# A change to a kernel

A Trainium2 kernel in raw Bass. Each change is traced through the code before it is run; then its result is given, and at the end why.

## The inputs

From the reference program:

~~~python
D_MODEL = 1024
BATCH = 1
SEQ = 256
DEPTH = 1
DEC_BATCH = 8
DEC_SEQ = 8
PAST_LEN = 1024
PAGE_SIZE = 128
HEAD_DIM = 64
CONV_WIDTH = D_MODEL // 4
CONV_GROUPS = CONV_WIDTH // HEAD_DIM
FOX_HEADS = (3 * D_MODEL // 8) // HEAD_DIM
MOBA_HEADS = (3 * D_MODEL // 8) // HEAD_DIM
FOX_WIDTH = FOX_HEADS * HEAD_DIM
MOBA_WIDTH = MOBA_HEADS * HEAD_DIM
MIX_WIDTH = CONV_WIDTH + FOX_WIDTH + MOBA_WIDTH
SHORT_CONV_W = 3
FFN_CONV_W = 3
D_FF = 2816
MOBA_BLOCK = 256
MOBA_TOPK = 3
Q_BLOCK = 128
LN_EPS = 1e-5
DN_ALPHA = (2 * DEPTH) ** 0.25
DN_BETA = (8 * DEPTH) ** -0.25
ATTN_SCALE = HEAD_DIM ** -0.5
IN_SIZES = (CONV_WIDTH, CONV_WIDTH, CONV_WIDTH,
            FOX_WIDTH, FOX_WIDTH, FOX_WIDTH, FOX_HEADS,
            MOBA_WIDTH, MOBA_WIDTH, MOBA_WIDTH)
N_IN = sum(IN_SIZES)
kernel_name = "hymba_conv_fox_moba_decoder_step"
~~~

The reference program's inputs, by name, type and shape:

~~~text
x_prompt: float32 [1, 256, 1024]
x_sample: float32 [8, 8, 1024]
cache_fox_k: float32 [1, 80, 128, 6, 64]
cache_fox_v: float32 [1, 80, 128, 6, 64]
cache_fox_logf: float32 [1, 80, 128, 6]
cache_moba_k: float32 [1, 80, 128, 6, 64]
cache_moba_v: float32 [1, 80, 128, 6, 64]
state_conv: float32 [1, 8, 2, 256]
state_ffn: float32 [1, 8, 2, 5632]
page_table: int32 [8, 8]
c_prompt: float32 [1, 1024]
c_sample: float32 [8, 1024]
w_ada: float32 [1, 1024, 6144]
b_ada: float32 [1, 6144]
w_in: float32 [1, 1024, 3078]
b_f: float32 [1, 6]
conv_w: float32 [1, 3, 256]
w_o: float32 [1, 1024, 1024]
ln1_g: float32 [1, 1024]
ln1_b: float32 [1, 1024]
w_up: float32 [1, 1024, 5632]
ffn_conv_w: float32 [1, 3, 5632]
ffn_conv_b: float32 [1, 5632]
w_down: float32 [1, 2816, 1024]
ln2_g: float32 [1, 1024]
ln2_b: float32 [1, 1024]
~~~

## The kernel

This version passes the check below. Parts that the changes do not touch are left out, as marked.

~~~python
from contextlib import ExitStack
import numpy as np
import concourse.bass as bass
from concourse import mybir
F32 = mybir.dt.float32
F32R = mybir.dt.float32r
I32 = mybir.dt.int32
ALU = mybir.AluOpType
ACT = mybir.ActivationFunctionType
AX = mybir.AxisListType
P = 128
D = 1024
KD = D // P
TP, SEQS, TS = 256, 8, 8
TSA = SEQS * TS
TOK = TP + TSA
HEADS, HD = 6, 64
AW = HEADS * HD
# ... lines 19 to 24 left out
FT = DFF // P
# ... lines 26 to 42 left out
CB, CC, CX, FQ, FK, FV, MQ, MK, MV = 0, 2, 4, 6, 9, 12, 15, 18, 21
N_PROJ = 24
# ... lines 45 to 54 left out
C_RANK = C_SCAN + TOK
# ... lines 56 to 58 left out
def constants():
# ... lines 60 to 90 left out
    c[:, C_SCAN:C_SCAN + TOK] = 1
    c[:, C_SCAN] = 0
    c[:, C_SCAN + TP:C_SCAN + TOK:TS] = 0
    c[:, C_RANK:C_RANK + NBLK] = 1 + np.arange(NBLK)
    return c.astype(np.float32)
class Chain:
    def __init__(self, eng, sem):
        self.eng, self.sem, self.start, self.turn, self.per, self.k = eng, sem, 0, 0, 0, 0
    def link(self, instruction):
        self.k += 1
        instruction.then_inc(self.sem, 1)
        self.eng.wait_ge(self.sem, self.turn * self.per + (self.start + self.k))
# ... lines 103 to 149 left out
def build(nc, a, o):
    ctx = ExitStack()
    with ctx:
        sem = lambda n: ctx.enter_context(nc.semaphore(n))
# ... lines 154 to 169 left out
        wff_h = sb("w_forget_hi", [P, KD, HEADS], F32R)
        wff_l = sb("w_forget_lo", [P, KD, HEADS], F32R)
        b_f = sb("b_forget", [HEADS, 1])
# ... lines 173 to 182 left out
        ncum = sb("minus_8_cum", [HEADS, TOK])
        lf_out = sb("logf_tokens", [P, 3, HEADS])
        H = region(2 * KD * TOK * 4)
        h_h = sb("h_hi", [P, KD, TOK], F32R, at=H)
        h_l = sb("h_lo", [P, KD, TOK], F32R, at=H + KD * TOK * 4)
        c_rows = sb("c_rows", [9, D], at=H + 8192)
        c_silu = sb("c_silu", [9, D], at=H + 12288)
        probs = sb("probs", [P, PAST + TSA], at=H)
        probs_t = sb("probs_t", [P, PAGES + 1, P], at=H + 4352)
        v_tok = sb("v_tok", [P, 2, 3, AW], at=H + 4352 + 4608)
        c_suffix = sb("c_suffix", [P, BP, P], at=H + 4352 + 4608 + 9216)
        y_t = sb("y_t", [P, KD, TOK], at=H)
        ff_last_t = sb("ff_last_t", [P, 44, 32], at=H + KD * TOK * 4)
        T = region(12096)
        bias_r = sb("bias_rows", [P, PAST + TSA], at=T)
        lf_rows = sb("lf_rows", [SEQS * PAGES, PAGE * HEADS], at=T)
        state_raw = sb("state_raw", [P, 46, 32], at=T + 4352)
        qblk = [sb(f"q_blocks{i}", [P, 2, 3, 64], at=T + 4352 + 1536 * i) for i in range(2)]
        y_row = sb("y_row", [P, AW], at=T + 7424)
        forget = sb("forget", [HEADS, 4, TOK], at=T + 4352)
        ext = [sb(f"ext{i}", [P, 2, 338], at=T + 2720 * i) for i in range(2)]
        acc2 = [sb(f"acc{i}", [P, 2, 336], at=T + (5440, 9408)[i]) for i in range(2)]
        ln_waste = sb("ln_squares", [P, D], at=T)
        act_f = sb("act_f", [P, TOK], at=T + 8128)
        R = region(8 * CHB)
        raw = [sb(f"raw{i}", [P, KD * CH], at=R + CHB * i) for i in range(4)]
        ln_scaled = sb("ln1_b_scaled", [P, 2, D], at=R)
        w_h = [sb(f"w_hi{i}", [P, KD * CH], F32R, at=R + CHB * (4 + i)) for i in range(2)]
        w_l = [sb(f"w_lo{i}", [P, KD * CH], F32R, at=R + CHB * (6 + i)) for i in range(2)]
        k_pages = [sb(f"k_pages{i}", [P, PAGES, AW], at=R + 2 * CHB + PAGES * AW * 4 * i) for i in range(2)]
        k_t = sb("k_t", [P, 2, PAIRS, PAST], at=R + 5 * CHB)
        XS = N_PROJ * TOK * 4
        X = region(56320)
        proj = sb("proj", [P, N_PROJ, TOK], at=X)
        v_pages = sb("v_pages", [P, 2, PAGES, AW], at=X + XS)
        k_tok = sb("k_tok", [P, 2, 3, AW], at=X + XS)
        lf_sum = sb("lf_sum", [P, 2, SEQS, 64], at=X + XS + 9216 + 5632)
        u_ext = sb("u_ext", [P, 2, 338], at=X + XS + 9216)
        u_acc = sb("u_acc", [P, 2, 336], at=X + XS + 9216 + 2816)
        rows = sb("rows", [P, 3, D], at=X + 24576)
        c_t = sb("silu_c_t", [P, KD * 9], at=X + 24576 + 12288)
        ln_rows = sb("ln_rows", [P, 3, D], at=X)
        ln_g = sb("ln1_g_row", [P, D], at=X + CC * TOK * 4)
        ln_gb1 = sb("ln1_g_b", [P, 2, D], at=X + XS)
        act_h = sb("act_hi", [P, FT, TOK], F32R, at=X)
        act_l = sb("act_lo", [P, FT, TOK], F32R, at=X + FT * TOK * 4)
        M = X + 56320 - 16384
        region(32768)
        mods = sb("mods", [P, 6, 2, D], at=M)
        ff_last = sb("ff_last", [P, 44, 32], at=M + 16384)
        ln_gb2 = sb("ln2_g_b", [P, 2, D], at=M + 16384 + 5632)
        SH_A, SC_A, GT_A, SH_F, SC_F, GT_F = range(6)
# ... lines 235 to 241 stand in the diff
            sem(n) for n in ("const_in", "tables_in", "x_in", "c_in", "small_in"))
        bias_in = [sem(f"bias_in{i}") for i in range(4)]
        bias_zeroed, state_zeroed, state_in, lf_in = sem("bias_zeroed"), sem("state_zeroed"), sem("state_in"), sem("lf_in")
        raw_in = [sem(f"raw_in{i}") for i in range(4)]
        hi_made, lo_made, w_used = sem("hi_made"), sem("lo_made"), sem("w_used")
        silu_made, ct_ready, ct_copied, ch_hi, ch_lo = (
            sem(n) for n in ("silu_made", "ct_ready", "ct_copied", "ch_hi", "ch_lo"))
        ada_made, ex_ready, mods_made, x_scaled = (
            sem(n) for n in ("ada_made", "ex_ready", "mods_made", "x_scaled"))
        rows_made, ht_ready, hh_made, hl_made = (sem(n) for n in ("rows_made", "ht_ready", "hh_made", "hl_made"))
        tile_ready, tile_moved = sem("tile_ready"), sem("tile_moved")
        wff_hi, wff_lo, ff_ready, absz_made, softplus_made, logf_made, cum_made = (
            sem(n) for n in ("wff_hi", "wff_lo", "ff_ready", "absz_made", "softplus_made", "logf_made", "cum_made"))
        tok_ready, toka_moved, tokv_moved, lft_ready, lfsum_zeroed, lfsum_made, suffix_ready, suffix_made = (
            sem(n) for n in ("tok_ready", "toka_moved", "tokv_moved", "lft_ready", "lfsum_zeroed", "lfsum_made", "suffix_ready",
                             "suffix_made"))
        logft_ready, logft_moved, convlast_made = sem("logft_ready"), sem("logft_moved"), sem("convlast_made")
        kv_stored, stored = sem("kv_stored"), sem("stored")
        ps_ready, pnb_made, pexp_made, pnorm_made, ppt_ready, ppt_moved, py_ready, py_moved = (
            sem(n) for n in ("ps_ready", "pnb_made", "pexp_made", "pnorm_made", "ppt_ready", "ppt_moved", "py_ready",
                             "py_moved"))
        newbias_zeroed, newbias_made, q_built, bias_built = (
            sem(n) for n in ("newbias_zeroed", "newbias_made", "q_built", "bias_built"))
        k_in = [sem(f"k_in{i}") for i in range(2)]
        v_in = [sem(f"v_in{i}") for i in range(4)]
        v_read, s_ready, stats_made, exp_made, inv_made = (
            sem(n) for n in ("v_read", "s_ready", "stats_made", "exp_made", "inv_made"))
        t_ready, moved_a, moved_v, pv_ready, yrow_made, yt_ready, yt_moved = (
            sem(n) for n in ("t_ready", "moved_a", "moved_v", "pv_ready", "yrow_made", "yt_ready", "yt_moved"))
        mixh_made, mixl_made = sem("mixh_made"), sem("mixl_made")
        outa_moved, outv_moved, back_ready = (
            sem(n) for n in ("outa_moved", "outv_moved", "back_ready"))
        ln_in, res_made, std_made, stat_made, normed, gain_made, scaled = (
            sem(n) for n in ("ln_in", "res_made", "std_made", "stat_made", "normed", "gain_made", "scaled"))
        g_b_in, gb_step, gb_made, final_made = (sem(n) for n in ("g_b_in", "gb_step", "gb_made", "final_made"))
        row0_made = sem("row0_made")
        eps_set = sem("eps_set")
        fflast_zeroed, tap_made, gate_made, actf_made, acth_made, actl_made, last_kept, fflast_made = (
            sem(n) for n in ("fflast_zeroed", "tap_made", "gate_made", "actf_made", "acth_made", "actl_made",
                             "last_kept", "fflast_made"))
        dve_step, pool_step, act_step, act_link, dve_misc = (
            sem(n) for n in ("dve_step", "pool_step", "act_step", "act_link", "dve_misc"))
        ext_moved, past_in, conv_made = sem("ext_moved"), sem("past_in"), sem("conv_made")
        w_ada, w_in, w_o, w_up, w_down = (a[n].rearrange("l r c -> (l r) c").rearrange("(k p) c -> p k c", p=P)
                                          for n in ("w_ada", "w_in", "w_o", "w_up", "w_down"))
        in_at = [P * t + (HEADS if t >= 15 else 0) for t in range(N_PROJ)]
# ... lines 288 to 297 left out
        def _(sp):
# ... lines 299 to 331 left out
            for j in range(N_IN):
# ... lines 333 to 337 left out
                if j == 0:
                    sp.dma_start(b_f[:, :], a["b_f"].rearrange("l h -> h l")).then_inc(small_in, 16)
# ... lines 340 to 369 left out
            def store_new():
                sp.wait_ge(toka_moved, 6)
                sp.wait_ge(tokv_moved, 6)
                for src, kind, po, so in ((v_tok, 0, "fv_p", "fv_s"), (v_tok, 1, "mv_p", "mv_s"),
                                             (k_tok, 0, "fk_p", "fk_s"), (k_tok, 1, "mk_p", "mk_s")):
# ... lines 375 to 378 left out
                sp.wait_ge(logft_moved, 1)
# ... lines 380 to 382 left out
            def store_conv():
                sp.wait_ge(convlast_made, 1)
                for g in range(4):
                    for at, n, dst in ((0, 16, o["conv_s"]), (16, 2, o["conv_p"])):
                        sp.dma_start(dst.rearrange("l b r (t g j) -> g (l b r) t j", g=4, j=32)[g],
# ... lines 388 to 440 left out
            for g in range(4):
                for at, n, dst in ((0, 16, o["ffn_s"]), (16, 2, o["ffn_p"])):
                    sp.dma_start(dst.rearrange("l b r (t g j) -> g (l b r) t j", g=4, j=32)[g],
# ... lines 444 to 454 left out
        def _(pe):
            mm = pe.matmul
            def product(out, lhs, rhs, start, stop):
                mm(out, lhs[0], rhs[0], start=start, stop=False)
                mm(out, lhs[0], rhs[1], start=False, stop=False)
                return mm(out, lhs[1], rhs[0], start=False, stop=stop)
# ... lines 461 to 466 left out
            def ada(d):
# ... lines 468 to 470 left out
                for half, w in enumerate(hi_lo(c)):
# ... lines 472 to 482 left out
                t.then_inc(ex_ready, 1)
            def block_to_features(b):
                pe.wait_ge(rows_made, b + 1)
                after(pe, hl_made, b - 1)
                for kk in range(2):
                    k = 2 * b + kk
                    for tt in range(3):
                        t = pe.transpose(ps[:, 4 + k % 4, tt * P:tt * P + NT[tt]],
                                         rows[0:NT[tt], tt, k * P:k * P + P], ident[0:NT[tt], 0:NT[tt]])
                t.then_inc(ht_ready, 1)
            for d in ADA1:
                ada(d)
                if d.a:
                    spread(ADA1[d.a - 1])
                if d.a % 2 and d.a >= 5:
                    block_to_features((d.a - 5) // 2)
            spread(ADA1[-1])
            block_to_features(BLK - 2)
            block_to_features(BLK - 1)
            def to_features():
                for tt in range(3):
                    if tt:
                        pe.wait_ge(rows_made, BLK + tt)
                    else:
                        pe.wait_ge(row0_made, 1)
                    for half in range(2):
                        for k in range(4):
                            kk = 4 * half + k
                            t = pe.transpose(ps[:, 2 * tt + half, k * P:k * P + NT[tt]],
                                             ln_rows[0:NT[tt], tt, kk * P:kk * P + P], ident[0:NT[tt], 0:NT[tt]])
                        t.then_inc(ht_ready, 1)
            h = (h_h, h_l)
            def product_tiles(c, bank, count_before):
                hi, lo = hi_lo(c)
                for m in range(2):
                    after(pe, tile_moved, c.j * 2 + (count_before + m - 7))
                    for k in range(KD):
                        t = product(ps[:, bank + m, 0:TOK], [w[:, k, m * P:m * P + P] for w in (hi, lo)],
                                    [x[:, k, :] for x in h], k == 0, k == KD - 1)
                    t.then_inc(w_used if m else tile_ready, 1)
            pe.wait_ge(hl_made, BLK)
            def in_step(c):
                pe.wait_ge(lo_made, c.n + 1)
                product_tiles(c, 2 * c.raw, 0)
            ring(pe, AT_IN, N_IN, in_step)
            pe.wait_ge(tile_moved, N_PROJ - 2)
            pe.wait_ge(lf_in, 16 * SEQS * PAGES)
# ... lines 530 to 547 stand in the diff
                out = ps[:, 3, bp * P:bp * P + P]
                flat = [lf_sum[:, n, 2 * bp:2 * bp + 2, :].rearrange("p b c -> p (b c)") for n in range(2)]
                mm(out, flat[0], const[:, C_TRI:C_TRI + P], start=True, stop=False)
                t = mm(out, flat[1], const[:, C_ONES:C_ONES + P], start=False, stop=True)
            t.then_inc(suffix_ready, 1)
            pe.wait_ge(logf_made, 1)
            for tt in range(3):
                t = pe.transpose(ps[0:NT[tt], 2, 8 * tt:8 * tt + HEADS], forget[:, 1, tt * P:tt * P + NT[tt]],
                                 ident[0:HEADS, 0:HEADS])
            t.then_inc(logft_ready, 1)
# ... lines 558 to 565 stand in the diff
                r = slice(HD * (hh % 2), HD * (hh % 2) + HD)
                for qt, at in ((0, 0), (1, P)):
                    keys = P * (qt + 1)
                    out = ps[:, n % 2, at:at + keys]
                    t = mm(out, proj[r, q + hh // 2, qt * P:qt * P + P], proj[r, k + hh // 2, 0:keys],
                           start=True, stop=kind == 1)
                    if kind == 0:
                        t = mm(out, const[0:HEADS, C_IDENT + hh:C_IDENT + hh + 1].to_broadcast([HEADS, P]),
                               ncum[:, 0:keys], start=False, stop=True)
                t.then_inc(ps_ready, 1)
            def with_ada(chunks):
                for i in chunks:
                    ada(ADA2[i])
                    if i:
                        spread(ADA2[i - 1])
            prompt_scores(0)
            prompt_scores(1)
# ... lines 583 to 588 stand in the diff
                for b, at in enumerate((0, P, 2 * P)):
                    t = pe.transpose(ps[:, 2 + n % 2, b * P:b * P + P], probs[:, base + at:base + at + P], ident)
                t.then_inc(ppt_ready, 1)
                if n + 2 < 2 * HEADS:
                    prompt_scores(n + 2)
                with_ada(WITH_HEAD[n][1:])
                pe.wait_ge(ppt_moved, n + 1)
                if hh % 2 == 0:
                    after(pe, py_moved, n // 2 - 1)
                bank, r = 4 + 3 * ((n // 2) % 2), HD * (hh % 2)
                pt = probs_t[:, 3 * (n % 2):3 * (n % 2) + 3, :]
                mm(ps[r:r + HD, bank, 0:TP], v_tok[:, kind, 0, HD * hh:HD * hh + HD],
                   pt[:, 0:2, :].rearrange("p a b -> p (a b)"), start=True, stop=True)
                t = mm(ps[r:r + HD, bank, P:TP], v_tok[:, kind, 1, HD * hh:HD * hh + HD], pt[:, 2, :],
                       start=False, stop=True, skip_group_check=True)
                if hh % 2:
                    t.then_inc(py_ready, 1)
            def move_free(stage, position):
                if position >= 3 and stage is not None:
                    e = EVACS[position - 3]
                    pe.wait_ge(moved_a if e == "A" else moved_v, evacs(stage, position - 3, e))
                elif stage is not None:
                    for e, s in (("A", moved_a), ("V", moved_v)):
                        pe.wait_ge(s, stage * PER[e] + BEFORE[e])
            def first_free(position):
                if position >= 3:
                    e = EVACS[position - 3]
                    pe.wait_ge(moved_a if e == "A" else moved_v, EVACS[:position - 2].count(e))
            def transpose_k(stage, u):
                position = 0
                for par in range(2):
                    pe.wait_ge(k_in[par], u * (16 * PAGES) + 16 * PAGES)
                    for p in range(PAIRS):
                        for half in range(2):
                            if stage is None:
                                first_free(position)
                            else:
                                move_free(stage, position)
                            for g in range(4):
                                t = pe.transpose(ps[:, 3 + position % 3, g * P:g * P + P],
                                                 k_pages[par][:, 4 * half + g, p * P:p * P + P], ident)
                            t.then_inc(t_ready, 1)
                            position += 1
            def scores(bp, kind, u):
                pe.wait_ge(q_built, u + 1)
                if kind == 0:
                    pe.wait_ge(bias_built, bp + 1)
                pe.wait_ge(moved_a, u * PER["A"] + BEFORE["A"])
                pe.wait_ge(moved_v, u * PER["V"] + BEFORE["V"])
                knew = (FK, MK)[kind]
                q = qblk[kind][:, :, :, :].rearrange("p a b c -> p (a b c)")
                for c in range(3):
                    for p in range(PAIRS):
                        for par in range(2):
                            out = ps[64 * par:64 * par + 64, c, 0:512 if c < 2 else TSA]
                            keys = k_t[:, par, p, c * 512:c * 512 + 512] if c < 2 else proj[:, knew + p, TP:TOK]
# ... lines 645 to 666 left out
            def values(stage, kind, u, last):
# ... lines 668 to 675 left out
                for page in range(PAGES):
                    if page % 2 == 0:
                        pe.wait_ge(v_in[page // 2], u * 64 + 64)
                    for par in range(2):
                        t = mm(ps[64 * par:64 * par + 64, 6, 0:AW], probs_t[:, page, 64 * par:64 * par + 64],
# ... lines 681 to 683 left out
                for par in range(2):
                    t = mm(ps[64 * par:64 * par + 64, 6, 0:AW], probs_t[0:TSA, PAGES, 64 * par:64 * par + 64],
                           v_tok[0:TSA, kind, 2, :], start=False, stop=True)
# ... lines 687 to 715 left out
            def project_step(c, x, k_of, start, stop):
# ... lines 717 to 719 left out
                for kk in range(2):
                    for m in range(KD):
                        at = kk * D + m * P
                        t = product(ps[:, m, 0:TOK], [w[c.slot][:, at:at + P] for w in (w_h, w_l)],
# ... lines 724 to 726 left out
            def back_to_tokens(n):
                pe.wait_ge(outa_moved, 4 * n + 4)
                pe.wait_ge(outv_moved, 4 * n + 4)
                for tt in range(3):
                    for k in range(KD):
                        t = pe.transpose(ps[0:NT[tt], 2 * tt + k // 4, (k % 4) * P:(k % 4) * P + P],
                                         y_t[:, k, tt * P:tt * P + NT[tt]], ident)
# ... lines 734 to 741 left out
            def up_step(c):
                pe.wait_ge(lo_made, c.n + 1)
                product_tiles(c, 2 * c.raw, N_PROJ)
            ring(pe, AT_UP, N_UP, up_step)
            pe.wait_ge(tile_moved, N_PROJ + 2 * N_UP)
# ... lines 747 to 757 left out
        def _(act):
            cp = ACT.Copy
            do = act.activation
            link = Chain(act, act_link).link
# ... lines 762 to 771 left out
                act.wait_ge(ex_ready, d.a + 1)
                do(mods[:, d.part, :, d.block * CH:d.block * CH + CH],
                   ps[:, d.spread_bank, :].rearrange("p (a c) -> p a c", a=2), cp,
                   bias=0.0 if d.part in (SH_A, SH_F) else 1.0).then_inc(mods_made, 1)
            def block_hi(b):
                act.wait_ge(ht_ready, b + 1)
                do(h_h[:, 2 * b:2 * b + 2, :], ps[:, 4 + 2 * b % 4:6 + 2 * b % 4, 0:TOK], cp).then_inc(hh_made, 1)
            for d in ADA1:
                round_hi(d.chunk, KD * CH)
                if d.a >= 3:
                    ada_mods(ADA1[d.a - 3])
                if d.a == 7:
                    block_hi(0)
            ada_mods(ADA1[-3])
            ada_mods(ADA1[-2])
            block_hi(1)
            ada_mods(ADA1[-1])
            block_hi(BLK - 2)
            round_hi(Chunk(AT_IN, 0, 0), KD * CH)
            block_hi(BLK - 1)
            def features_hi():
                for tt in range(3):
                    for half in range(2):
                        act.wait_ge(ht_ready, BLK + 2 * tt + half + 1)
                        do(h_h[:, 4 * half:4 * half + 4, tt * P:tt * P + NT[tt]],
                           ps[:, 2 * tt + half, :].rearrange("p (k t) -> p k t", k=4)[:, :, 0:NT[tt]],
                           cp).then_inc(hh_made, 1)
            act.wait_ge(small_in, 48)
            do(wff_h[:, :, :], wff[:, :, :], cp).then_inc(wff_hi, 1)
            def move_tiles(c, bank):
                for m in range(2):
                    act.wait_ge(w_used if m else tile_ready, c.n + 1 if m else c.j + 1)
                    do(proj[:, bass.ds(c.j * 2 + m, 1), :].rearrange("p o t -> p (o t)"),
                       ps[:, bank + m, 0:TOK], cp).then_inc(tile_moved, 1)
            some = SEQS * PAGES // 2 // (N_IN - 4)
            for j in range(1, N_IN):
                c = Chunk(AT_IN, j // 4, j % 4)
                round_hi(c, KD * CH)
                for n in range(some * (j - 4), some * (j - 3)) if j >= 4 else ():
                    load_logf(act, SEQS * PAGES // 2 + n)
                move_tiles(c.before(), 2 * c.before().raw)
            last = Chunk(AT_IN, N_IN // 4 - 1, 3)
            move_tiles(last, 2 * last.raw)
            round_hi(ADA2[0].chunk, KD * CH)
            def take_tokens(n):
                act.wait_ge(tok_ready, n + 1)
                dst, kind, tt = token_tiles[n]
# ... lines 819 to 829 stand in the diff
                after(act, ppt_ready, n - 1)
                for qt, at, w in ((0, 0, P), (1, P, TP)):
                    t = do(probs[:, 384 * (n % 2) + at:384 * (n % 2) + at + w], ps[:, n % 2, at:at + w], ACT.Exp,
                           bias=p_nb[:, n, qt:qt + 1], scale=SCALE, accum_out=p_sum[:, n, qt:qt + 1])
                t.then_inc(pexp_made, 1)
            def next_hi(chunks):
                for i in chunks:
                    if i + 1 < N_ADA2:
                        round_hi(ADA2[i + 1].chunk, KD * CH)
            prompt_exp(0)
            for n in range(2 * HEADS):
                next_hi(WITH_HEAD[n][:1])
                if n + 1 < 2 * HEADS:
                    prompt_exp(n + 1)
                act.wait_ge(ppt_ready, n + 1)
                do(probs_t[:, 3 * (n % 2):3 * (n % 2) + 3, :],
                   ps[:, 2 + n % 2, 0:384].rearrange("p (b q) -> p b q", b=3), cp).then_inc(ppt_moved, 1)
                next_hi(WITH_HEAD[n][1:])
                for i in WITH_HEAD[n]:
                    if i:
                        ada_mods(ADA2[i - 1])
                if n % 2:
                    act.wait_ge(py_ready, n // 2 + 1)
                    q = (FQ, MQ)[n // HEADS] + (n % HEADS) // 2
                    do(proj[:, q, 0:TP], ps[:, 4 + 3 * ((n // 2) % 2), 0:TP], cp).then_inc(py_moved, 1)
            def move(position, stage_ready):
                act.wait_ge(t_ready, stage_ready)
                bank = 3 + position % 3
                if position < 12:
                    par, p, half = position // 6, position % 6 // 2, position % 2
                    do(k_t[:, par, p, 512 * half:512 * half + 512], ps[:, bank, :], cp).then_inc(moved_a, 1)
                else:
                    g = 4 * (position - 12)
                    do(probs_t[:, g:g + 4, :], ps[:, bank, :].rearrange("p (g r) -> p g r", g=4), cp)\
                        .then_inc(moved_a, 1)
            ada_mods(ADA2[-1])
            for position in range(12):
                if EVACS[position] == "A":
                    move(position, position + 1)
            def unit_exp(kind, u):
                act.wait_ge(stats_made, u + 1)
                do(probs[:, :], probs[:, :] if kind else psf[:, 0:PAST + TSA], ACT.Exp, bias=u_nb[:, 0:1], scale=SCALE,
                   accum_out=u_sum[:, 0:1]).then_inc(exp_made, 1)
            def unit(kind, u, last):
                base = u * 15 + (12 + 1)
                if not last:
                    for position in range(6):
# ... lines 877 to 887 left out
                do(y_row[:, :], ps[:, 6, 0:AW], cp, scale=u_inv[:, 0:1]).then_inc(yrow_made, 1)
# ... lines 889 to 900 left out
            def move_out(n):
                act.wait_ge(w_used, (AT_UP, AT_DOWN + N_DOWN)[n])
                for m in range(0, KD, 2):
                    do(y_t[:, m, :], ps[:, m, 0:TOK], cp).then_inc(outa_moved, 1)
            move_out(0)
            def norm(n):
                for tt in range(3):
                    act.wait_ge(res_made, 3 * n + tt + 1)
                    r = slice(0, NT[tt])
                    row, x, s = ln_rows[r, tt, :], xt[r, tt, :], ln_s[r, tt, :]
                    link(do(s[:, 1:2], s[:, 0:1], cp, scale=-1.0 / D))
                    link(do(ln_waste[r, :], row, ACT.Square, bias=s[:, 1:2], accum_out=s[:, 2:3]))
# ... lines 913 to 922 left out
            def conv_in(c):
# ... lines 924 to 926 left out
                for m in range(2):
# ... lines 928 to 930 left out
                    do(e[:, m, 258:338].rearrange("p (b t) -> p b t", b=SEQS)[:, :, 2:10],
                       ps[:, bank, TP:TOK].rearrange("p (b t) -> p b t", b=SEQS), cp).then_inc(tile_moved, 1)
            def first_tap(c):
                e, acc = ext[c.slot], acc2[c.slot]
                act.wait_ge(past_in, c.j + 1)
                act.wait_ge(tile_moved, c.j * 2 + (N_PROJ + 2))
# ... lines 937 to 962 left out
            for k, c in enumerate((last.before(), last)):
# ... lines 964 to 972 left out
        def _(dve):
            chain = Chain(dve, dve_step)
            link = chain.link
            stt = dve.scalar_tensor_tensor
# ... lines 977 to 993 left out
            def block_lo(b):
                dve.wait_ge(hh_made, b + 1)
                dve.tensor_sub(h_l[:, 2 * b:2 * b + 2, :], ps[:, 4 + 2 * b % 4:6 + 2 * b % 4, 0:TOK],
# ... lines 997 to 1006 left out
            dve.wait_ge(mods_made, N_ADA1)
            for tt in range(3):
                t = dve.tensor_mul(rows[0:NT[tt], tt, at], xt[0:NT[tt], tt, at], mods[0:NT[tt], SC_A, PR[tt], at])
            link(t)
            dve.wait_ge(rows_made, BLK - 1)
            for tt in range(3):
                t = dve.tensor_add(rows[0:NT[tt], tt, at], rows[0:NT[tt], tt, at], mods[0:NT[tt], SH_A, PR[tt], at])
            t.then_inc(rows_made, 1)
            block_lo(BLK - 2)
            make_lo(Chunk(AT_IN, 0, 0), KD * CH)
            block_lo(BLK - 1)
            def features_lo():
                for tt in range(3):
                    for half in range(2):
                        dve.wait_ge(hh_made, BLK + 2 * tt + half + 1)
                        s = (slice(None), slice(4 * half, 4 * half + 4), slice(tt * P, tt * P + NT[tt]))
                        dve.tensor_sub(h_l[s], ps[:, 2 * tt + half, :].rearrange("p (k t) -> p k t", k=4)
                                       [:, :, 0:NT[tt]], h_h[s].bitcast(F32)).then_inc(hl_made, 1)
            dve.wait_ge(wff_hi, 1)
            dve.tensor_sub(wff_l[:, :, :], wff[:, :, :], wff_h[:, :, :].bitcast(F32)).then_inc(wff_lo, 1)
            u_s = u_ext[:, :, 258:338].rearrange("p c (b t) -> p c b t", b=SEQS)
            def short_conv(c):
                dve.tensor_copy(u_s[:, c, :, 0:2], st_t[:, 44 + c, 0:16].rearrange("p (b r) -> p b r", r=2))
                dve.tensor_mul(u_s[:, c, :, 2:10], proj[:, CC + c, TP:TOK].rearrange("p (b t) -> p b t", b=SEQS),
                               proj[:, CX + c, TP:TOK].rearrange("p (b t) -> p b t", b=SEQS))
                link(dve.tensor_mul(u_ext[:, c, 2:258], proj[:, CC + c, 0:TP], proj[:, CX + c, 0:TP]))
                link(dve.tensor_scalar(u_acc[:, c, :], u_ext[:, c, 0:336], st_t[:, 44 + c, 16:17], None, ALU.mult))
                for j in (1, 2):
                    link(stt(u_acc[:, c, :], u_ext[:, c, j:j + 336], st_t[:, 44 + c, 16 + j:17 + j], u_acc[:, c, :],
                             ALU.mult, ALU.add))
                dve.tensor_mul(proj[:, CB + c, 0:TP], proj[:, CB + c, 0:TP], u_acc[:, c, 0:TP])
                new = proj[:, CB + c, TP:TOK].rearrange("p (b t) -> p b t", b=SEQS)
                got = u_acc[:, c, 256:336].rearrange("p (b t) -> p b t", b=SEQS)[:, :, 2:10]
                dve.tensor_mul(new, new, got)
                dve.tensor_copy(conv_last[:, c, 0:16].rearrange("p (b r) -> p b r", r=2), u_s[:, c, :, 8:10])
                link(dve.tensor_copy(conv_last[:, c, 16:18], u_ext[:, c, 256:258]))
            for j in range(1, N_IN):
                make_lo(Chunk(AT_IN, j // 4, j % 4), KD * CH)
                if j == N_IN - 5:
                    dve.wait_ge(state_in, 16 * 4 * 5)
                    dve.transpose(st_t[:, :, :], state_raw[:, :, :]).then_inc(dve_misc, 1)
                    dve.wait_ge(dve_misc, 1)
                    link(dve.memset(u_ext[:, :, 0:2], 0.0))
                if j == N_IN - 4:
                    dve.wait_ge(tile_moved, CX + 2)
                    short_conv(0)
# ... lines 1053 to 1063 stand in the diff
            for hh in range(HEADS):
# ... lines 1065 to 1088 stand in the diff
                .then_inc(suffix_made, 1)
            dve.wait_ge(logft_ready, 1)
# ... lines 1091 to 1096 stand in the diff
                t.then_inc(newbias_made, 1)
            def prompt_stats(n):
                kind, hh = n // HEADS, n % HEADS
                dve.wait_ge(ps_ready, n + 1)
                s = ps[:, n % 2, :]
                if kind == 0:
                    v = s[:, 0:384].rearrange("p (b k) -> p b k", b=3)[:, 0:3:2, :]
                    mask = const[:, C_DIAG:C_DIAG + P].unsqueeze(1).to_broadcast([P, 2, P])
                    link(dve.tensor_add(v, v, mask))
                else:
                    sl = float(slopes()[hh] / SCALE)
                    stt(s[:, 0:P], const[:, C_ALIBI + P:C_ALIBI + 2 * P], sl, s[:, 0:P], ALU.mult, ALU.add)
                    link(stt(s[:, P:3 * P], const[:, C_ALIBI:C_ALIBI + 2 * P], sl, s[:, P:3 * P], ALU.mult, ALU.add))
                dve.tensor_reduce(p_max[:, n, 0:1], s[:, 0:P], AX.X, ALU.max)
                link(dve.tensor_reduce(p_max[:, n, 1:2], s[:, P:3 * P], AX.X, ALU.max))
                dve.tensor_scalar(p_nb[:, n, :], p_max[:, n, :], -SCALE, None, ALU.mult).then_inc(pnb_made, 1)
            prompt_stats(0)
            for n in range(2 * HEADS):
                if n + 1 < 2 * HEADS:
                    prompt_stats(n + 1)
                dve.wait_ge(pexp_made, n + 1)
                link(dve.reciprocal(p_inv[:, n, :], p_sum[:, n, :]))
                base = 384 * (n % 2)
                dve.tensor_scalar(probs[:, base:base + P], probs[:, base:base + P], p_inv[:, n, 0:1], None, ALU.mult)
                dve.tensor_scalar(probs[:, base + P:base + 384], probs[:, base + P:base + 384], p_inv[:, n, 1:2], None,
                                  ALU.mult).then_inc(pnorm_made, 1)
                for i in WITH_HEAD[n]:
                    if i + 1 < N_ADA2:
                        make_lo(ADA2[i + 1].chunk, KD * CH)
                    ada_rows(ADA2[i])
            def move(position, stage_ready):
                dve.wait_ge(t_ready, stage_ready)
                bank = 3 + position % 3
                if position < 12:
                    par, p, half = position // 6, position % 6 // 2, position % 2
                    dve.tensor_copy(k_t[:, par, p, 512 * half:512 * half + 512], ps[:, bank, :]).then_inc(moved_v, 1)
                elif position == 12:
                    dve.tensor_copy(probs_t[:, 0:4, :], ps[:, bank, :].rearrange("p (g r) -> p g r", g=4))\
                        .then_inc(moved_v, 1)
                else:
                    dve.tensor_copy(probs_t[0:TSA, PAGES, :], ps[0:TSA, bank, 0:P]).then_inc(moved_v, 1)
            for position in range(12):
                if EVACS[position] == "V":
                    move(position, position + 1)
            def unit_stats(bp, kind, u):
                dve.wait_ge(s_ready, u + 1)
# ... lines 1143 to 1145 left out
                if kind == 0:
                    link(dve.tensor_add(new, new, mask))
                    link(dve.tensor_reduce(u_max[:, 0:1], psf[:, 0:PAST + TSA], AX.X, ALU.max))
                    dve.tensor_scalar(u_nb[:, 0:1], u_max[:, 0:1], -SCALE, None, ALU.mult).then_inc(stats_made, 1)
                    return
                link(dve.tensor_reduce(gates[:, 0:NBLK], psf[:, 0:PAST].rearrange("p (b k) -> p b k", b=NBLK), AX.X,
                                       ALU.add))
                link(dve.tensor_reduce(gates[:, 4:5], gates[:, 0:NBLK], AX.X, ALU.min))
                link(stt(pick[:, 0:NBLK], gates[:, 0:NBLK], gates[:, 4:5], const[:, C_RANK:C_RANK + NBLK],
                         ALU.is_equal, ALU.mult))
                link(dve.tensor_reduce(pick[:, 4:5], pick[:, 0:NBLK], AX.X, ALU.max))
                link(dve.tensor_scalar(pen[:, 0:NBLK], pick[:, 0:NBLK], pick[:, 4:5], NEG, ALU.is_equal, ALU.mult))
                dve.tensor_add(probs[:, PAST:PAST + TSA], new, mask)
                for b in range(NBLK):
                    at = slice(MBLK * b, MBLK * (b + 1))
                    t = stt(probs[:, at], psf[:, at], pen[:, b:b + 1],
                            const[:, C_MOBAPAST + MBLK * b:C_MOBAPAST + MBLK * (b + 1)], ALU.add, ALU.add)
                link(t)
                link(dve.tensor_reduce(u_max[:, 0:1], probs[:, :], AX.X, ALU.max))
                dve.tensor_scalar(u_nb[:, 0:1], u_max[:, 0:1], -SCALE, None, ALU.mult).then_inc(stats_made, 1)
# ... lines 1166 to 1206 left out
            for n, (at, frm, cnt) in enumerate(((0, CB, 2), (2, FQ, 3), (5, MQ, 3))):
# ... lines 1208 to 1213 left out
            def move_out(n):
                dve.wait_ge(w_used, (AT_UP, AT_DOWN + N_DOWN)[n])
                for m in range(1, KD, 2):
                    dve.tensor_copy(y_t[:, m, :], ps[:, m, 0:TOK]).then_inc(outv_moved, 1)
            move_out(0)
            def residual(n, tt, gate):
                r = slice(0, NT[tt])
                dve.wait_ge(back_ready, 3 * n + tt + 1)
                row = ln_rows[r, tt, :]
                link(dve.tensor_mul(row, mods[r, gate, PR[tt], :], psf[r, 1024 * tt:1024 * tt + D]))
                stt(row, xt[r, tt, :], ALPHA, row, ALU.mult, ALU.add, accum_out=ln_s[r, tt, 0:1]).then_inc(res_made, 1)
            def inverse_std(n, tt):
                s = ln_s[0:NT[tt], tt, :]
                dve.wait_ge(std_made, 3 * n + tt + 1)
                link(dve.reciprocal(s[:, 4:5], s[:, 3:4]))
                dve.tensor_mul(s[:, 5:6], s[:, 1:2], s[:, 4:5]).then_inc(stat_made, 1)
            def ffn_rows(tt):
                r = slice(0, NT[tt])
                dve.wait_ge(normed, tt + 1)
                link(dve.tensor_mul(ln_rows[r, tt, :], xt[r, tt, :], mods[r, SC_F, PR[tt], :]))
# ... lines 1234 to 1248 left out
            link(t)
# ... lines 1250 to 1257 left out
            def conv(c):
                e, acc = ext[c.slot], acc2[c.slot]
                dve.wait_ge(tap_made, c.j + 1)
                for m in range(2):
                    tile = st_t[:, bass.ds(c.j + m * FT, 1), :].rearrange("p o r -> p (o r)")
                    for j in (1, 2):
                        t = stt(acc[:, m, :], e[:, m, j:j + 336], tile[:, 16 + j:17 + j], acc[:, m, :],
                                ALU.mult, ALU.add)
                        if m == 0 or j == 1:
                            link(t)
                t.then_inc(conv_made, 1)
            def gate_value(c):
# ... lines 1270 to 1273 left out
                link(dve.tensor_mul(act_f[:, 0:TP], acc[:, 0, 0:TP], acc[:, 1, 0:TP]))
                s = [acc[:, m, 256:336].rearrange("p (b t) -> p b t", b=SEQS)[:, :, 2:10] for m in range(2)]
                dve.tensor_mul(act_f[:, TP:TOK].rearrange("p (b t) -> p b t", b=SEQS), s[0], s[1])\
# ... lines 1277 to 1303 left out
            for k, c in enumerate((last.before(), last)):
# ... lines 1305 to 1318 left out
            for tt in (1, 2):
                inverse_std(1, tt)
                r = slice(0, NT[tt])
                dve.wait_ge(ln_in, 64)
                link(stt(ln_rows[r, tt, :], ln_rows[r, tt, :], ln_s[r, tt, 1:2], ln_gb2[r, 0, :], ALU.add, ALU.mult))
                stt(xt[r, tt, :], ln_rows[r, tt, :], ln_s[r, tt, 4:5], ln_gb2[r, 1, :], ALU.mult, ALU.add)\
                    .then_inc(final_made, 1)
        @block.gpsimd
        def _(pool):
# ... lines 1328 to 1333 left out
            for b in range(BLK - 1):
# ... lines 1335 to 1337 left out
                for tt in range(3):
                    n = NT[tt]
# ... lines 1340 to 1342 left out
                for tt in range(3):
                    n = NT[tt]
# ... lines 1345 to 1351 left out
            pool.wait_ge(cum_made, 1)
# ... lines 1353 to 1366 left out
            def build_bias(bp):
                after(pool, s_ready, bp * 2 - 1)
                pool.tensor_tensor(bias_r[:, 0:PAST].rearrange("p (g s) -> p g s", g=PAGES),
                                   c_suffix[:, bass.ds(bp, 1), :].to_broadcast([P, PAGES, P]),
                                   const[:, C_PAGEM:C_PAGEM + PAGES].unsqueeze(2).to_broadcast([P, PAGES, P]),
                                   ALU.mult).then_inc(bias_built, 1)
            pool.wait_ge(tile_moved, N_PROJ)
            pool.wait_ge(suffix_made, 1)
# ... lines 1375 to 1393 left out
            def scale_row(n, gb, tt):
                r = slice(0, NT[tt])
# ... lines 1396 to 1416 left out
            def keep_last(c):
                pool.wait_ge(tap_made, c.j + 1)
                e = ext[c.slot]
                for m in range(2):
                    dst = ff_last[:, bass.ds(c.j + m * FT, 1), :].rearrange("p o r -> p (o r)")
                    pool.tensor_copy(dst[:, 0:16].rearrange("p (b r) -> p b r", r=2),
                                     e[:, m, 258:338].rearrange("p (b t) -> p b t", b=SEQS)[:, :, 8:10])
                    t = pool.tensor_copy(dst[:, 16:18], e[:, m, 256:258])
# ... lines 1425 to 1428 left out
NAMES = ["x_prompt", "x_sample", "cache_fox_k", "cache_fox_v", "cache_fox_logf", "cache_moba_k", "cache_moba_v",
         "state_conv", "state_ffn", "page_table", "c_prompt", "c_sample", "w_ada", "b_ada", "w_in", "b_f", "conv_w",
# ... lines 1431 to 1450 left out
~~~

## The check

Each version is built for the chip and then run in the instruction-level simulator with its race detector on. The run must end, and the outputs must be finite and agree with the reference within bounds. A version can fail by a data race, a semaphore race, a deadlock, NaN or inf, wrong values, a read of memory that it has not written, or a refusal by the build. The simulator fills memory that was never written with NaN and refuses most reads of bytes that still belong to an earlier tile. The race detector takes semaphore waits and drains, with what follows from them, as order. Queue order serves between TensorE's matmuls and transposes, except in the row-tile case below; on another engine it does not order a compute instruction's write after an earlier compute instruction's read, whatever the distance. It also counts as data races, when nothing orders them, two engines on one PSUM bank and 32-partition quadrant, reads included; two matmuls from different row tiles of one tiling mode into one bank and quadrant; and two Pool instructions in which different Q7 cores both read or both write the same 16 partitions, the cores being counted from each operand's start partition. A wait on an engine's compute instruction covers its earlier compute instructions. Most reads of SBUF or PSUM bytes last written under another tensor's name are refused, padding included.

## Change 1, to the kernel above

~~~diff
--- before.py
+++ after.py
@@ -235,7 +235,7 @@
         ps = ctx.enter_context(nc.psum_tensor("ps", [P, 8, 512], F32))
         psf = ps[:, :, :].rearrange("p b c -> p (b c)")
         ident = const[:, C_IDENT:C_IDENT + P]
-        token_tiles = [(kv, kind, tt) for kv in (v_tok, k_tok) for kind in range(2) for tt in range(3)]
+        token_tiles = [(kv, kind, tt) for kv in (k_tok, v_tok) for kind in range(2) for tt in range(3)]
         NT = [P, P, TSA]
         PR = [0, 0, 1]
         const_in, tables_in, x_in, c_in, small_in = (
@@ -530,18 +530,23 @@
             for hh in range(HEADS):
                 t = pe.transpose(ps[:, 1, 64 * hh:64 * hh + 64], lf_rows[:, hh:PAGE * HEADS:HEADS], ident[0:64, 0:64])
             t.then_inc(lft_ready, 1)
-            pe.wait_ge(wff_lo, 1)
-            pe.wait_ge(tile_moved, N_PROJ)
-            for k in range(KD):
-                t = product(ps[0:HEADS, 0, 0:TOK], [wff_h[:, k, :], wff_l[:, k, :]], [x[:, k, :] for x in h],
-                            k == 0, k == KD - 1)
-            t.then_inc(ff_ready, 1)
-            for n, (at, tt) in enumerate((at, tt) for at in (FV, MV, FK, MK) for tt in range(3)):
+            def tokens(n):
+                at, tt = (FK, MK, FV, MV)[n // 3], n % 3
                 after(pe, (toka_moved, tokv_moved)[n % 2], (n - 2) // 2)
                 for p in range(PAIRS):
                     t = pe.transpose(ps[0:NT[tt], 4 + n % 4, p * P:p * P + P],
                                      proj[:, at + p, tt * P:tt * P + NT[tt]], ident)
                 t.then_inc(tok_ready, 1)
+            pe.wait_ge(tile_moved, N_PROJ)
+            for n in range(4):
+                tokens(n)
+            pe.wait_ge(wff_lo, 1)
+            for k in range(KD):
+                t = product(ps[0:HEADS, 0, 0:TOK], [wff_h[:, k, :], wff_l[:, k, :]], [x[:, k, :] for x in h],
+                            k == 0, k == KD - 1)
+            t.then_inc(ff_ready, 1)
+            for n in range(4, 12):
+                tokens(n)
             pe.wait_ge(tables_in, 16)
             pe.wait_ge(lfsum_made, 1)
             for bp in range(BP):
@@ -558,8 +563,6 @@
             pe.wait_ge(cum_made, 1)
             pe.wait_ge(toka_moved, 6)
             pe.wait_ge(tokv_moved, 6)
-            pe.wait_ge(suffix_made, 1)
-            pe.wait_ge(logft_moved, 1)
             def prompt_scores(n):
                 kind, hh = n // HEADS, n % HEADS
                 q, k = ((FQ, FK), (MQ, MK))[kind]
@@ -583,6 +586,9 @@
             for n in range(2 * HEADS):
                 kind, hh = n // HEADS, n % HEADS
                 with_ada(WITH_HEAD[n][:1])
+                if n == 0:
+                    pe.wait_ge(suffix_made, 1)
+                    pe.wait_ge(logft_moved, 1)
                 pe.wait_ge(pnorm_made, n + 1)
                 after(pe, ppt_moved, n - 1)
                 base = 384 * (n % 2)
@@ -819,11 +825,12 @@
                 do(dst[0:NT[tt], kind, tt, :], ps[0:NT[tt], 4 + n % 4, 0:AW], cp).then_inc(toka_moved, 1)
             take_tokens(0)
             take_tokens(2)
+            take_tokens(4)
             act.wait_ge(absz_made, 1)
             do(forget[:, 2, :], forget[:, 1, :], ACT.Exp, scale=-1.0).then_inc(act_step, 1)
             act.wait_ge(act_step, 1)
             do(forget[:, 3, :], forget[:, 2, :], ACT.Ln, bias=1.0).then_inc(softplus_made, 1)
-            for n in range(4, 12, 2):
+            for n in range(6, 12, 2):
                 take_tokens(n)
             def prompt_exp(n):
                 act.wait_ge(pnb_made, n + 1)
@@ -1053,11 +1060,14 @@
                 if j == N_IN - 3:
                     short_conv(1)
                     dve.transpose(conv_last_t[:, :, :], conv_last[:, :, :]).then_inc(convlast_made, 1)
+            def take_tokens(n):
+                dve.wait_ge(tok_ready, n + 1)
+                dst, kind, tt = token_tiles[n]
+                dve.tensor_copy(dst[0:NT[tt], kind, tt, :], ps[0:NT[tt], 4 + n % 4, 0:AW]).then_inc(tokv_moved, 1)
+            take_tokens(1)
+            take_tokens(3)
             make_lo(ADA2[0].chunk, KD * CH)
             dve.wait_ge(tables_in, 16)
-            dve.wait_ge(ff_ready, 1)
-            link(dve.tensor_scalar(forget[:, 0, :], ps[0:HEADS, 0, 0:TOK], b_f[:, 0:1], None, ALU.add))
-            stt(forget[:, 1, :], forget[:, 0, :], -1.0, forget[:, 0, :], ALU.mult, ALU.max).then_inc(absz_made, 1)
             dve.wait_ge(lfsum_zeroed, 1)
             dve.wait_ge(lft_ready, 1)
             lf = [lf_sum[:, n, :, 0:PAGES * HEADS].rearrange("p b (g h) -> p b g h", h=HEADS) for n in range(2)]
@@ -1065,24 +1075,23 @@
                 t = dve.tensor_copy(lf[0][:, :, :, hh],
                                     ps[:, 1, 64 * hh:64 * hh + 64].rearrange("p (b g) -> p b g", g=PAGES))
             link(t)
-            def take_tokens(n):
-                dve.wait_ge(tok_ready, n + 1)
-                dst, kind, tt = token_tiles[n]
-                dve.tensor_copy(dst[0:NT[tt], kind, tt, :], ps[0:NT[tt], 4 + n % 4, 0:AW]).then_inc(tokv_moved, 1)
-            take_tokens(1)
-            take_tokens(3)
+            dve.wait_ge(ff_ready, 1)
+            link(dve.tensor_scalar(forget[:, 0, :], ps[0:HEADS, 0, 0:TOK], b_f[:, 0:1], None, ALU.add))
+            stt(forget[:, 1, :], forget[:, 0, :], -1.0, forget[:, 0, :], ALU.mult, ALU.max).then_inc(absz_made, 1)
             for g in range(PAGES - 2, -1, -1):
                 t = dve.tensor_add(lf[1][:, :, g, :], lf[1][:, :, g + 1, :], lf[0][:, :, g + 1, :])
                 if g:
                     link(t)
             t.then_inc(lfsum_made, 1)
+            take_tokens(5)
+            take_tokens(7)
             dve.wait_ge(softplus_made, 1)
             stt(forget[:, 1, :], forget[:, 0, :], 0.0, forget[:, 3, :], ALU.min, ALU.subtract).then_inc(logf_made, 1)
             dve.wait_ge(logf_made, 1)
             link(dve.tensor_tensor_scan(forget[:, 2, :], const[0:HEADS, C_SCAN:C_SCAN + TOK], forget[:, 1, :], 0.0,
                                         ALU.mult, ALU.add))
             dve.tensor_scalar(ncum[:, :], forget[:, 2, :], -1.0 / SCALE, None, ALU.mult).then_inc(cum_made, 1)
-            for n in range(5, 12, 2):
+            for n in (9, 11):
                 take_tokens(n)
             dve.wait_ge(suffix_ready, 1)
             dve.tensor_copy(c_suffix[:, :, :], ps[:, 3, :].rearrange("p (b s) -> p b s", b=BP))\
@@ -1091,6 +1100,7 @@
             for tt in range(3):
                 t = dve.tensor_copy(lf_out[0:NT[tt], tt, :], ps[0:NT[tt], 2, 8 * tt:8 * tt + HEADS])
             t.then_inc(logft_moved, 1)
+            dve.wait_ge(cum_made, 1)
             dve.wait_ge(newbias_zeroed, 1)
             for par in range(2):
                 t = dve.tensor_copy(bias_r[64 * par:64 * par + HEADS, PAST:PAST + TSA], ncum[:, TP:TOK])
~~~

### Trace

1. The hunks, in order.
- H1: `token_tiles` now lists `k_tok` (n=0..5) before `v_tok` (n=6..11).
- H2 (PE): `tokens(n)` uses the order FK, MK, FV, MV and banks 4+n%4. Trips 0..3 come before the forget product (bank 0, reads `h_h`, `h_l`, increments `ff_ready`); trips 4..11 come after it.
- H3/H4 (PE): the waits on `suffix_made` and `logft_moved` move from before `prompt_scores` into trip n=0, after `with_ada(WITH_HEAD[0][:1])`.
- H5 (ACT): `take_tokens(4)` moves before the `absz_made` wait.
- H6 (DVE): `take_tokens(1)` and `(3)` come right after the `N_IN` loop; the `ff_ready` block leaves this place.
- H7 (DVE): the `ff_ready` block follows the `lf[0]` copies; takes 5 and 7 come before `softplus_made`, takes 9 and 11 after `cum_made`.
- H8 (DVE): a new `wait_ge(cum_made, 1)` before the `bias_r` copies.

2. Index mapping. n//3 = 0,1,2,3 gives FK, MK, FV, MV. `token_tiles` gives (k,0), (k,1), (v,0), (v,1), with tt = n%3. n=4 is MK, tt=1, going to `k_tok[:,1,1]`; n=11 is MV, tt=2, going to `v_tok[:,1,2]`. Source and destination agree.

3. Does a `v_tok` write hit `h` while the forget product still reads it? `v_tok` lies at H+8960..H+18176. `h_h` spans H..H+10240 and `h_l` H+10240..H+20480, so they overlap. The first v takes are n=6 (ACT) and n=7 (DVE), which wait for `tok_ready` 7 and 8. Those increments come from transposes issued after the product, and a wait on an engine's compute instruction covers its earlier compute instructions. The takes that run early (0..3) write `k_tok` only. Closed.

4. Early `k_tok` writes. `k_tok` is at X+30720, 2·3·384·4 = 9216 bytes, up to X+39936. `u_ext` starts at X+XS+9216 = X+39936, so the two are disjoint; `lf_sum` is higher still. `rows` (X+24576..X+36864) and `c_t` (from X+36864) do overlap `k_tok`. PE reads `rows` in `block_to_features`, earlier than `tokens(0)`, so `tok_ready` covers it. The DVE and Pool writes of `rows` are covered by PE's `rows_made` waits. The reader of `c_t` is left out; it belongs to the silu stage ahead of `ada(ADA1)`. `mods` starts at X+56320−16384 = X+39936, beyond `k_tok`.

5. Token bank reuse. The body of `after` is left out; its uses such as `after(pe, ppt_moved, n - 1)` read as a wait for that count when it is positive. n=4 needs take 0 out of bank 4: (4−2)//2 = 1, `toka_moved` ≥ 1. n=5 needs `tokv_moved` ≥ 1, which is take 1. n=11 has (9)//2 = 4, the fourth DVE take, n=7, bank 7. DVE still takes 1,3,5,7,9,11 in order and ACT 0,2,…,10, so the counts keep their meaning. Before `tokens(0)`, `pe.wait_ge(tile_moved, N_PROJ)` frees banks 4..7 from the projection tiles, and it also covers bank 0 for the product.

6. Deadlock. PE order: lft transposes, tokens 0..3, `wff_lo`, product, tokens 4..11, `lfsum_made`.
- DVE: takes 1 and 3 need only tokens 0..3. `wff_lo` was made much earlier.
- `make_lo(ADA2[0])` follows ACT's `round_hi(ADA2[0])`, which precedes ACT's takes.
- ACT: take 4 needs `tok_ready` 5, that is the product and `toka_moved` 1, both available. `absz_made` needs `ff_ready`, behind DVE's waits on `tables_in`, `lfsum_zeroed` and `lft_ready`.
- Token 6 needs `toka_moved` 2 and token 7 needs `tokv_moved` 2, both met. DVE takes 5 and 7 therefore run before `softplus_made`.
- Token 8 needs take 4, token 9 take 5, token 10 take 6 (after softplus, which ACT reaches), and token 11 take 7.
- `lfsum_made` comes before take 5 on DVE.
No cycle appears.

7. DVE neighbours. The take of bank 5 or 7 runs beside ACT on banks 4 and 6, so the banks differ. The `forget` block writes T+4352.., over `state_raw`. `state_raw` was read by the transpose that DVE waited on through `dve_misc`. The `lf[1]` adds follow `link(t)` on the copies and the `lfsum_zeroed` wait. The number of `link` calls is unchanged. `absz_made`, `softplus_made` and `logf_made` keep their chain. H8 orders the `ncum` read after its write and is met by DVE's own earlier increment.

8. What the two moved waits guarded. `suffix_made` covers DVE's read of bank 3 into `c_suffix`; `logft_moved` covers DVE's read of bank 2 into `lf_out`. Now ahead of them on PE run `prompt_scores(0)`, `prompt_scores(1)` and `with_ada(WITH_HEAD[0][:1])`. The probs transposes into `ps[:, 2 + n % 2]` come after the relocated waits, so banks 2 and 3 are guarded for those.

9. `prompt_scores(0/1)` write banks 0 and 1.
- Bank 0 was last read by DVE's `tensor_scalar(forget[:, 0, :], ps[0:HEADS, 0, ...])`.
- Bank 1 was last read by the `lf[0]` copies.
- Both come before the `cum_made` instruction on DVE, and `pe.wait_ge(cum_made, 1)` stays.
- The inputs `proj` and `ncum` are covered by `tile_moved` and `cum_made`.
No conflict there.

10. Does the early `ada(ADA2[0])` touch bank 2 or 3? The body of `ada`, its banks and `WITH_HEAD` are left out. The printed head loop uses banks 0 and 1 for scores, 2 and 3 for the probs transposes, and 4 and 7 for outputs. `with_ada` runs among these in every trip, with no printed wait on `ppt_moved` before it at the top of a trip. That leaves banks 5 and 6 as the ones the printed lines do not claim. Those were last read by takes 9 and 10, covered by the waits `toka_moved` ≥ 6 and `tokv_moved` ≥ 6 that remain. With i=0, `spread` is skipped.

11. SBUF orderings that hung on the moved waits.
- ACT's `prompt_exp(0)` writes `probs` at H..H+4352. It waits on `pnb_made`, which DVE increments after the suffix and `lf_out` copies in its queue, so they are covered.
- `probs_t` at H+4352..H+8960 is written after `ppt_ready`.
- `c_suffix` at H+18176 overlaps `h_l`. Its write waits for `suffix_ready`, a PE increment after the product.
- DVE's `prompt_stats(0)` reads bank 0 after `ps_ready`, while PE may write bank 1 or the ada bank, which are different banks.

12. Stores and later readers. `store_new` waits for both `toka_moved` and `tokv_moved` at 6, which covers all twelve tiles whatever their order. The PE value matmuls read `v_tok` after the same two waits. Totals remain 6, 6 and 12 for `tok_ready`. No buffer grows and no operand kind is new.

13. Weighing. The mapping is consistent, the counts hold and no wait cycle was found. The riskiest new access is the `v_tok` write over `h_h` and `h_l`. It is closed by `wait_ge(tok_ready, n + 1)` for n ≥ 6, since the forget product now precedes `tokens(4..11)` on PE. The remaining exposure is the unprinted bank of the first `ada(ADA2[0])`, which could race with DVE's reads of bank 2 or 3; the printed lines give no sign of it. The forecast is a pass.

Verdict before the run: it passes the check (chance of passing: 80 in 100).

### Result

The version passed the check.

## Why change 1 passed

A near version failed with a data race:

~~~text
RaceCondition: Single-core race (core 0)
READ(minus_8_cum_80) without proper synchronization with prior op WRITE(minus_8_cum_80) which is DVE instruction #87, but this READ is only synchronized with DVE instructions through #86.
Prior Instruction I-7068 : DVE TensorScalarPtr wait:S[dve_step]>=21 out=[dt.float32@minus_8_cum_80_set:[[320, 6], [1, 320]]] in=[dt.float32@forget_98_set+640:[[1280, 6], [1, 320]], -8] op0=AluOpType.mult reverse0=False op1=AluOpType.bypass reverse1=False apply_transpose=False is_tensor_scalar_addr=False is_scalar_tensor_tensor=False is_tensor_tensor_scan=False negate_second_output=False  update:S[cum_made]++1
[cut]
~~~

From that version to this one:

~~~diff
--- before.py
+++ after.py
@@ -1101,4 +1101,5 @@
                 t = dve.tensor_copy(lf_out[0:NT[tt], tt, :], ps[0:NT[tt], 2, 8 * tt:8 * tt + HEADS])
             t.then_inc(logft_moved, 1)
+            dve.wait_ge(cum_made, 1)
             dve.wait_ge(newbias_zeroed, 1)
             for par in range(2):
~~~

The weakest place was the DVE read of `ncum[:, TP:TOK]` into `bias_r`, after DVE's own `tensor_scalar(ncum[:, :], ...)`. The near version lacks `dve.wait_ge(cum_made, 1)`. Its message names that write (I-7068, DVE #87) and a read synchronised only through #86, likely the linked scan. The reader is cut from the message; the one-line repair, which stands just before the `bias_r` copies and removes the fault, points to them.

In the earlier passing kernel a round trip protected this read. Take 5 followed the write, PE's token 9 waited for `tokv_moved` ≥ (9−2)//2 = 3, and DVE then waited for `tok_ready` 10. The change moves takes 5 and 7 ahead of the write. Tokens 9 and 11 wait for counts 3 and 4, both raised before it. `suffix_ready` and `logft_ready` precede PE's `cum_made` wait, so they carry nothing about it. The line that increments `newbias_zeroed` is left out; the failed run shows that it did not carry the order either. The added wait restores the order.

The rule fits the message: on DVE a same-engine read needs a semaphore chain to the write or an explicit drain. The Trainium skill, "VectorE: DVE Perf Modes", also calls such a read-after-write unsafe, but measured that one intervening DVE op removed the stale read. Six lie between here (two takes, the `c_suffix` copy, three `lf_out` copies), so the checker is stricter than that measurement. Harm on a chip: not run.

The trace in hindsight. No step's conclusion is found false, but one argument in step 10 does not hold. Step 7 decided it: "H8 orders the `ncum` read after its write". It did not find that moving takes 5 and 7 removed the old chain through `tokv_moved` and `tok_ready`. Step 13 ranked the `v_tok` write over `h_h` and `h_l` as riskiest; step 3 closes that correctly, but the near version's run failed on `ncum`. Step 10 guessed banks 5 and 6 for the unprinted `ada`; the missing `ppt_moved` wait at the top of a trip does not rule out banks 2 and 3, because from the second trip on the trip before has already passed `pe.wait_ge(ppt_moved, n + 1)`, and "in every trip" rests on `WITH_HEAD`, which is left out; steps 4 and 5 rested on left-out lines (the `c_t` reader, the body of `after`). The pass settles, for the simulator, that `ada(ADA2[0])` does not race with the reads of banks 2 and 3; it does not confirm which banks `ada` uses.

To carry over. When instructions that increment a semaphore move ahead of a write on the same engine, check each later same-engine read of that buffer: its order may have come from a round trip through another engine that waited on those increments.
